# A change to a kernel

A Trainium2 kernel in raw Bass. Each change is traced through the code before it is run; then its result is given, and at the end why.

## The inputs

From the reference program:

~~~python
D_MODEL = 1024
BATCH = 1
SEQ = 256
DEPTH = 2
N_MIXERS = 4
ALPHA = (2 * DEPTH) ** 0.25
BETA = (8 * DEPTH) ** -0.25
LN_EPS = 1e-5
ML_HEADS = 4
ML_DV = D_MODEL // ML_HEADS
ML_DK = ML_DV // 2
ML_CHUNK = 64
ML_IN = 2 * ML_HEADS * ML_DK + 2 * D_MODEL + 4 * ML_HEADS
GLA_HEADS = 4
GLA_DK = D_MODEL // 2 // GLA_HEADS
GLA_DV = D_MODEL // GLA_HEADS
GLA_RANK = 16
GLA_TAU = 16.0
GLA_CHUNK = 32
GLA_IN = 2 * GLA_HEADS * GLA_DK + 2 * D_MODEL + 2 * GLA_RANK
LRU_WIDTH = D_MODEL
LRU_BLOCKS = 4
LRU_BW = LRU_WIDTH // LRU_BLOCKS
CONV_WIDTH = 4
LRU_C = 8.0
LRU_IN = 2 * LRU_WIDTH
MLA_HEADS = 8
MLA_NOPE = 128
MLA_ROPE = 64
MLA_DV = 128
MLA_Q_RANK = 384
MLA_KV_RANK = 256
MLA_IN = MLA_Q_RANK + MLA_KV_RANK + MLA_ROPE
ROPE_THETA = 10000.0
Q_BLOCK = 128
N_EXPERTS = 16
EXPERT_FF = 1024
CAPACITY_FACTOR = 2
N_MLSTM = (DEPTH - 0 + N_MIXERS - 1) // N_MIXERS
N_GLA = (DEPTH - 1 + N_MIXERS - 1) // N_MIXERS
N_LRU = (DEPTH - 2 + N_MIXERS - 1) // N_MIXERS
HEAD_DIM = 64
def setup_inputs(seed=0):
    out = dict(first_inputs(seed))
    for name, value in second_inputs(seed + 1).items():
        if name != "x":
            out[name + "_2"] = value
    for name, value in third_inputs(seed + 2).items():
        if name != "x":
            out[name + "_3"] = value
    return out
def setup_inputs(seed=0):
    import zlib
    import numpy as np
    out = dict(_drawn_inputs(seed))
    spreads = {}
    factors = {'mlstm_norm_g': 3.41,
     'gla_norm_g': 3.893,
     'l0_norm_g_2': 4.005,
     'l0_nsa_gate_b_2': 5.298,
     'l0_cmp_pe_k_2': 8.0,
     'mem_norm_g_2': 8.0,
     'pool_scale_3': 2.822,
     'c_w_in_3': 5.794,
     'c_w_out_3': 5.714,
     'rel_bias_3': 8.0,
     'final_norm_3': 2.789}
    for name, (base, spread) in spreads.items():
        noise = np.random.default_rng([zlib.crc32(name.encode()), seed]).standard_normal(out[name].shape)
        drawn = base * np.exp(spread * noise) if base else spread * noise
        out[name] = jnp.asarray(drawn.astype(out[name].dtype))
    for name, factor in factors.items():
        out[name] = (out[name] * factor).astype(out[name].dtype)
    return out
~~~

## The kernel

This version passes the check below. Parts that the changes do not touch are left out, as marked.

~~~python
import math
from contextlib import ExitStack, contextmanager
import numpy as np
import concourse.bass as bass
from concourse import mybir
F32 = mybir.dt.float32
F32R = mybir.dt.float32r
I32 = mybir.dt.int32
ALU = mybir.AluOpType
ACT = mybir.ActivationFunctionType
AX = mybir.AxisListType.X
P = 128
T = 256
TT = T // P
D = 1024
DC = D // P
BANK = 512
# ... lines 18 to 34 left out
E, CAP, FF = 16, 2 * T // 16, 1024
# ... lines 36 to 126 left out
        self.ps = ctx.enter_context(nc.psum_tensor("accumulators", [P, 8, BANK], F32))
# ... lines 128 to 136 left out
        self.late = None
# ... lines 138 to 165 left out
    def place(self, name, shape, dt=F32, offset=None):
        return self.nc.alloc_sbuf_tensor_at(name, shape, dt, offset=self.at[name] if offset is None else offset)
# ... lines 168 to 174 left out
        after = max(self.half_free[slot])
# ... lines 176 to 203 left out
        slot, after = 2 * pair, quarters(pair)
# ... lines 205 to 242 left out
    def highs(self, act, end):
        while self.highs_made < min(end, len(self.pieces)):
            p = self.pieces[self.highs_made]
            if p.start == 0:
                p.stream.wait_loaded(act, p.unit)
            if p.after > 0:
                act.wait_ge(self.used, p.after)
            act.copy(p.high(), p.raw()).then_inc(self.high_ready, 1)
            self.highs_made += 1
# ... lines 252 to 281 left out
    def busy(self, pe, bank, n):
        for _ in range(n):
            pe.matmul(self.ps[:, bank, 0:T], self.const("ident"), self.cst[:, 0:T], start=True, stop=True)
# ... lines 285 to 299 left out
        entries, before = self.entries, self.stages - 1
# ... lines 301 to 334 left out
        self.n, self.stream, self.unit, self.start, self.size, self.buffer, self.after = n, stream, unit, start, size, buffer, after
# ... lines 336 to 374 left out
        for place, src in self.parts[u]:
# ... lines 376 to 400 left out
    def piece(self, i):
        return self.pieces[0][0].n + i
# ... lines 403 to 408 left out
        units, sizes, self.first, self.per, self.step, self.widths = [], [], [], [], [], []
# ... lines 410 to 477 left out
class RmsTail:
# ... lines 479 to 481 left out
        self.sums = m.small[:, 0:8].rearrange("p (r t h) -> p r t h", r=2, t=TT)
        self.rstd = m.small[:, 8:12].rearrange("p (r t) -> p r t", r=2)
# ... lines 484 to 488 left out
    def half(self, t, h):
        return self.m.x[:, t, h * BANK:(h + 1) * BANK]
# ... lines 491 to 530 left out
    def scalar(self, act, s):
# ... lines 532 to 543 left out
        def root(r, t):
            roots[0] += 1
            act.wait_ge(s["mean_ready"], roots[0])
            f = self.rstd[:, r, t:t + 1]
            act.activation(f, f, ACT.Sqrt).then_inc(s["std_ready"], 1)
# ... lines 549 to 552 left out
        ahead = 0
        if self.final is None:
            ahead = 2
# ... lines 556 to 572 left out
    def vector(self, dve, s, acc, add, last):
# ... lines 574 to 586 left out
        def root(r, t):
            f = self.rstd[:, r, t:t + 1]
            dve.wait_ge(s["std_ready"], self.means)
            link(dve.reciprocal(f, f))
            return f
# ... lines 592 to 596 left out
        def normed(t):
            f = factor(0, t)
            dve.wait_ge(s["gain_loaded"], 16)
            x = self.m.x[:, t, :]
            dve.scalar_tensor_tensor(x, x, f, self.gain_rows, ALU.mult, ALU.mult).then_inc(s["normed"], 1)
# ... lines 602 to 621 left out
            dve.tensor_scalar(self.rows_place[:, 0, :], self.rows_place[:, 0, :], f, None, ALU.mult).then_inc(s["rows_scaled"], 1)
# ... lines 623 to 625 left out
            dve.scalar_tensor_tensor(x, x, f, self.gain_rows[:, BANK:2 * BANK], ALU.mult, ALU.mult).then_inc(s["normed"], 1)
            return
        if self.final is not None:
# ... lines 629 to 634 left out
            ahead = 0
        else:
# ... lines 637 to 639 left out
            ahead = 2
# ... lines 641 to 646 left out
class LateTail(RmsTail):
# ... lines 648 to 691 left out
        m.late = None
# ... lines 693 to 696 left out
    def scalar(self, act, s):
        gain = self.m.columns[self.gain] if self.final is None else self.both_gains
        def square(r, t, h, done, counted):
            act.wait_ge(done, 2 * t + h + 1)
            junk = self.junk(t, h) if r == 0 else self.m.ps[:, 4 + 2 * t + h, :]
            act.activation(junk, self.half(t, h), ACT.Square, scale=D ** -0.5, accum_out=self.sums[:, r, t, h:h + 1]).then_inc(counted, 1)
        def high(c):
            if self.final is not None and c == 0:
                act.wait_ge(s["stored"], 1)
            act.wait_ge(s["turned"], self.turn_of(c) + 1)
            act.activation(self.m.xT_r[:, c, 0, :], self.pair(c), ACT.Copy, scale=gain[:, c:c + 1]).then_inc(s["scalar_moved"], 1)
        square(0, 0, 0, s["residual"], s["squares"])
        square(0, 0, 1, s["residual"], s["squares"])
        for c in range(3):
            high(c)
        square(0, 1, 0, s["residual"], s["squares"])
        high(3)
        high(4)
        square(0, 1, 1, s["residual"], s["squares"])
        for c in range(5, DC):
            high(c)
        if self.final is not None:
            for t in range(TT):
                for h in range(2):
                    square(1, t, h, s["normed"], s["again"])
            act.wait_ge(s["mean_ready"], 1)
            act.activation(self.rstd[:, 0], self.rstd[:, 0], ACT.Sqrt).then_inc(s["std_ready"], 1)
        act.wait_ge(s["mean_ready"], 1 if self.final is None else 2)
        act.activation(self.factor, self.factor, ACT.Sqrt).then_inc(s["std_ready"], 1)
# ... lines 726 to 729 left out
    def vector(self, dve, s, acc, add, last):
# ... lines 731 to 733 left out
        def low(c):
            dve.wait_ge(s["scalar_moved"], c + 2 if c % 2 == 1 and c < DC - 1 else c + 1)
            dve.scalar_tensor_tensor(self.m.xT_r[:, c, 1, :], self.pair(c), gain[:, c:c + 1],
                                     self.m.xT_r[:, c, 0, :].bitcast(F32), ALU.mult, ALU.subtract).then_inc(s["vector_moved"], 1)
        self.m.xT_made = lambda pe, c: self.halves_made(pe, s, c)
        self.m.late = self
# ... lines 740 to 747 left out
        sums = self.sums
        if self.final is None:
            dve.wait_ge(s["squares"], 2 * TT)
            dve.scalar_tensor_tensor(self.factor, sums[:, 0, :, 0], self.eps, sums[:, 0, :, 1], ALU.add, ALU.add).then_inc(s["mean_ready"], 1)
        low(6)
        low(7)
        if self.final is not None:
            f = self.rstd[:, 0]
            dve.wait_ge(s["gain_loaded"], 16)
            dve.wait_ge(s["squares"], 2 * TT)
            for t in range(TT):
                for h in range(2):
                    x = self.half(t, h)
                    dve.tensor_tensor(x, x, self.gain_rows[:, h * BANK:(h + 1) * BANK], ALU.mult).then_inc(s["normed"], 1)
# ... lines 762 to 765 left out
            dve.tensor_tensor(self.factor, self.factor, sums[:, 1, :, 1], ALU.add).then_inc(s["mean_ready"], 1)
# ... lines 767 to 781 left out
class LnTail:
    def __init__(self, m, layer, i, norm, into, scratch=None, eps=1e-5, gain=None, amid=(), ahead=0):
        self.gain, self.amid, self.ahead = gain, dict(amid), ahead
        self.early_pieces = 2 if ahead else 1
# ... lines 786 to 788 left out
        self.mv = m.small[:, 24:28].rearrange("p (t k) -> p t k", t=TT)
        self.rstd, self.shift, self.warm = m.small[:, 28:30], m.small[:, 30:32], m.small[:, 32:33]
        self.then = None
# ... lines 792 to 807 left out
    def half(self, t, h):
        return self.m.x[:, t, h * BANK:(h + 1) * BANK]
    def place(self, t, h):
        return self.m.ps[:, 2 * t + h, :]
# ... lines 812 to 849 left out
    def tensor(self, pe, s):
        m = self.m
        ident = m.const("ident")
        if self.into == "router":
            self.route(pe, s)
# ... lines 855 to 864 stand in the diff
                        last.then_inc(s["turned"], 1)
    def warm_root(self, act, s):
# ... lines 867 to 869 left out
    def scalar(self, act, s):
        m = self.m
        def root(t):
            act.wait_ge(s["var_ready"], t + 1)
            act.activation(self.rstd[:, t:t + 1], self.rstd[:, t:t + 1], ACT.Sqrt).then_inc(s["std_ready"], 1)
        def normed(t, h):
            act.wait_ge(s["shift_ready"], t + 1)
            act.activation(self.half(t, h), self.place(t, h), ACT.Identity, scale=self.rstd[:, t:t + 1],
                           bias=self.shift[:, t:t + 1]).then_inc(s["scalar_normed"], 1)
        if self.into == "router":
# ... lines 880 to 886 left out
            root(1)
            act.activation(self.warm, m.const("ones")[:, 0:1], ACT.Exp).then_inc(s["warmed"], 1)
            act.wait_ge(s["warmed"], 2)
            return
# ... lines 891 to 901 stand in the diff
                           bias=self.b[:, c:c + 1]).then_inc(s["scalar_moved"], 1)
        if self.into == "mixer":
            if self.gain is not None:
# ... lines 905 to 912 stand in the diff
        m = self.m
        self.link = link = chain(dve, s["router_steps"])
# ... lines 915 to 919 left out
    def centre(self, dve, s):
        link, sums = self.link, self.m.ps[:, 4, 0:2 * E]
        dve.wait_ge(s["router_summed"], 1)
        link(dve.tensor_copy(self.offset, sums[:, E:2 * E]))
        dve.scalar_tensor_tensor(self.weights, bview(sums[:, 0:E], 1, DC), -1.0 / D, self.weights, ALU.mult, ALU.add).then_inc(s["router_centred"], 1)
# ... lines 925 to 941 left out
    def normed(self, dve, s, residual=None):
# ... lines 943 to 945 left out
        def piece(t, h):
            residual(t, h).then_inc(s["residual"], 1)
# ... lines 948 to 955 left out
        def aggregate(t):
            dve.wait_ge(s["stats"], 2 * t + 2 if self.into == "router" else t + 3)
            aggregates(dve.bn_aggr(self.mv[:, t, :], self.stats[:, t, :, :]))
            dve.tensor_scalar(self.rstd[:, t:t + 1], self.mv[:, t, 1:2], self.eps, None, ALU.add).then_inc(s["var_ready"], 1)
# ... lines 960 to 989 left out
        stat(1, 1)
# ... lines 991 to 998 stand in the diff
            m.xT_made = lambda pe, c: pe.wait_ge(s["vector_moved"], c + 1)
        if self.into == "mixer":
            m.lows(dve, self.then.piece(self.early_pieces))
# ... lines 1002 to 1010 left out
class Out:
    def __init__(self, m, stream, chunks, lhs, tail, bank=0, hidden=None):
        self.m, self.stream, self.chunks, self.lhs, self.tail, self.bank, self.hidden = m, stream, chunks, lhs, tail, bank, hidden
        tail.bank = (bank + 4) % 8
    def place(self, t, h):
        return self.m.ps[:, self.bank + 2 * t + h, :]
# ... lines 1017 to 1071 left out
    def highs(self, act, i):
        self.m.highs(act, self.stream.piece(i))
    def lows(self, dve, i):
        self.m.lows(dve, self.stream.piece(i))
    def scalar(self, act, s, warm=True):
        self.m.highs(act, self.stream.last_piece() + 1 + AHEAD)
        if warm:
            self.tail.warm_root(act, s)
        self.tail.scalar(act, s)
    def vector(self, dve, s, add=1.0, ahead=AHEAD):
        self.m.lows(dve, self.stream.last_piece() + 1 + ahead)
        self.tail.vector(dve, s, self.place, add, lambda eng: self.stream.wait_used(eng, self.stream.n - 1))
class JoinedOut:
# ... lines 1085 to 1100 left out
    def scalar(self, act, s):
        self.m.highs(act, self.stream.last_piece() + 1)
        self.tail.warm_root(act, self.own(s))
        self.tail.scalar(act, self.own(s))
    def vector(self, dve, s):
        self.m.lows(dve, self.stream.last_piece() + 1)
        self.tail.vector(dve, self.own(s), self.out.place, 1.0, lambda eng: self.stream.wait_used(eng, self.stream.n - 1))
# ... lines 1108 to 1140 left out
def mlstm(m, in_stream, out_stream, tail):
# ... lines 1142 to 1157 left out
    stats, mv, rstd = ([m.small[:, 64 + 18 * h + a:64 + 18 * h + a + n] for h in range(H)] for a, n in ((0, 12), (12, 4), (16, 2)))
# ... lines 1159 to 1175 left out
    proj = Projection(m, in_stream, ("gates", "turned", "turned", "head_rows", "head_rows", "row_sigmoid", "row_sigmoid"),
                      {GATES: (G, gb), Q: q, K: keys, V: v_parts[0], V + 1: v_parts[1], O: o[0], O + 1: o[1]})
# ... lines 1178 to 1184 left out
    with m.stage("mlstm", *proj.names, *joined.names, "exp_in", "exp_out", "gates_ready", "rows_turned", "m_ready", "em_ready", "back_turned",
# ... lines 1186 to 1189 left out
        def _(sp):
# ... lines 1191 to 1193 left out
            def ahead(eng):
# ... lines 1195 to 1203 left out
        def _(pe):
# ... lines 1205 to 1237 left out
            def sums(h, d):
# ... lines 1239 to 1301 left out
        def _(act):
# ... lines 1303 to 1315 left out
            def root(h):
                act.wait_ge(s["eps_added"], h + 1)
                act.activation(rstd[h], rstd[h], ACT.Sqrt).then_inc(s["std_ready"], 1)
# ... lines 1319 to 1487 left out
def moe(m, stream, layer, routed, tail, after_rows, under=None):
# ... lines 1489 to 1513 left out
    sums = (2, 6)
# ... lines 1515 to 1523 left out
    tail.then = stream_after(m, stream)
# ... lines 1525 to 1527 left out
    with m.stage("moe", "max_ready", "exp_ready", "steps", "aff_ready", "aff_turned", "pos_ready", "pos_turned", "sel_ready", "selg_ready",
# ... lines 1529 to 1551 left out
        def _(pool):
# ... lines 1553 to 1562 left out
                diagonals(pool, m.norm_rows[:, k, :], after_gains[k])
            if under:
# ... lines 1565 to 1571 stand in the diff
            def gather(c, place, at):
                for t in range(TT):
                    last = pe.matmul(place, m.x_permuted[:, t, c, :], sel[:, t].rearrange("p e j -> p (e j)")[:, at], start=(t == 0), stop=(t == TT - 1))
# ... lines 1575 to 1604 left out
            def summed(q):
# ... lines 1606 to 1617 left out
                for t in range(TT):
                    for half in range(2):
                        pe.matmul(m.ps[:, sums[t] + half, :], scatter[:, q, t * P:(t + 1) * P],
                                  out[:, half * BANK:(half + 1) * BANK], start=True, stop=True).then_inc(s["summed"], 1)
            def spread_rows(k, place):
                pe.wait_ge(s["rows_diagonal"], k + 1)
                for half in range(2):
                    last = pe.matmul(row_bank[:, half * BANK:(half + 1) * BANK], ones, place[:, half * BANK:(half + 1) * BANK], start=True, stop=True)
                last.then_inc(s["rows_spread"], 1)
            def residual():
                if under:
                    pe.wait_ge(s["bias_lines"], 1)
                for t in range(TT):
                    for half in range(2):
                        pe.matmul(tail.place(t, half), ident, tail.half(t, half), start=True, stop=False)
            pe.sem_inc(m.entered, 1)
            m.busy(pe, 2, 3)
# ... lines 1635 to 1641 stand in the diff
                    for half in range(2):
                        for e in range(EQ):
                            last = pe.matmul(down[e * CAP:(e + 1) * CAP, half * BANK:(half + 1) * BANK], hT[:, c, e * CAP:(e + 1) * CAP],
                                             stream.slot(first + e // 2)[:, e % 2 * D + half * BANK:e % 2 * D + (half + 1) * BANK],
# ... lines 1646 to 1661 left out
            for q in range(QUADS):
                for j in range(0, 3 * DC, 2):
# ... lines 1664 to 1714 left out
                    for c in range(4):
# ... lines 1716 to 1718 left out
                        for half in range(2):
                            for e in duo:
                                tokens = xin[:, q, at, e * CAP:(e + 1) * CAP] if j < 2 * DC else hT[:, at, e * CAP:(e + 1) * CAP]
                                last = pe.matmul(acc[e * CAP:(e + 1) * CAP, half * BANK:(half + 1) * BANK], tokens,
                                                 stream.part(first + e, c)[:, half * BANK:(half + 1) * BANK],
# ... lines 1724 to 1726 left out
                        if (q, j, c) == (0, 0, 1):
# ... lines 1728 to 1733 stand in the diff
            def xin_first():
# ... lines 1735 to 1747 left out
            for t in range(TT):
                act.activation(m.x[:, t, :], m.x[:, t, :], ACT.Identity, scale=routed.rstd[:, t:t + 1],
                               bias=routed.shift[:, t:t + 1]).then_inc(s["normed"], 1)
            for q in range(QUADS):
# ... lines 1752 to 1773 left out
                act.copy(out[:, 0:BANK], down[:, 0:BANK]).then_inc(s["scalar_half"], 1)
# ... lines 1775 to 1777 left out
        def _(dve):
# ... lines 1779 to 1795 left out
            def apply_row(k):
                dve.wait_ge(s["normed"], TT)
# ... lines 1798 to 1804 left out
            dve.tensor_tensor(aff, logits, bview(rmax, 2, E), ALU.subtract).then_inc(s["max_ready"], 1)
# ... lines 1806 to 1870 left out
def gla(m, in_stream, out_stream, tail):
    LOW, Q, K, V, Z = 0, 1, 2, 3, 5
    H, DK, DV, R = 4, P, 2 * P, GLA_RANK
# ... lines 1874 to 1886 left out
    stats, mv, rstd = ([m.small[:, 64 + 18 * h + a:64 + 18 * h + a + n] for h in range(H)] for a, n in ((0, 12), (12, 4), (16, 2)))
# ... lines 1888 to 1901 left out
    proj = Projection(m, in_stream, ("low_rank", "turned", "turned", "plain", "plain", "row_silu", "row_silu"),
                      {LOW: lowT, Q: q, K: keys, V: v[0], V + 1: v[1], Z: z[0], Z + 1: z[1]})
# ... lines 1904 to 1914 left out
    with m.stage("gla", *proj.names, *joined.names, "gate_w_scaled", "bias_ready", "gates_made", "sizes", "negatives", "exp_out", "ln_out", "steps", "sums_ready",
# ... lines 1916 to 1918 left out
        def _(sp):
            m.load_router(sp, tail.norm[2])
            in_stream.fill(sp, in_stream.n)
            def ahead(eng):
# ... lines 1923 to 2039 left out
            def root(h):
                act.wait_ge(s["eps_added"], h + 1)
                act.activation(rstd[h], rstd[h], ACT.Sqrt).then_inc(s["std_ready"], 1)
# ... lines 2043 to 2195 left out
class MemoryUnder:
# ... lines 2197 to 2208 left out
        self.late, self.early = w[:, 1024:2048], w[:, 5120:6144]
# ... lines 2210 to 2216 left out
    def half(self, c):
        return self.m.ps[:, c % 4 // 2, c % 2 * T:c % 2 * T + T]
# ... lines 2219 to 2281 left out
    def scalar(self, act, s, q):
        m = self.m
        if q == 0:
            act.wait_ge(s["memory_loaded"], 16)
            for t in range(TT):
                act.activation(m.work[:, 0:D], self.mem[:, t, :], ACT.Square, accum_out=self.ss[:, t:t + 1]).then_inc(s["squares"], 1)
                act.wait_ge(s["squares"], t + 1)
            act.wait_ge(s["mean_ready"], 1)
            act.activation(self.ss, self.ss, ACT.Sqrt).then_inc(s["root_ready"], 1)
        if q == 1:
            act.wait_ge(s["angles_ready"], 1)
            act.activation(self.ret[0], self.cos[:, T:2 * T], ACT.Sin).then_inc(s["tables_made"], 1)
            act.activation(self.ret[1], self.sin[:, T:2 * T], ACT.Sin).then_inc(s["tables_made"], 1)
        if q in (1, 2):
            act.wait_ge(s["piece_used"], 4 * q)
            act.copy(self.early if q == 1 else self.late, m.ps[:, 0:2, :].rearrange("p b n -> p (b n)")).then_inc(s["kept"], 1)
        if q == 3:
            act.wait_ge(s["hidden_turned"], QUADS)
            act.activation(self.attn[0], self.cos[:, 0:T], ACT.Sin).then_inc(s["tables_made"], 1)
            act.activation(self.attn[1], self.sin[:, 0:T], ACT.Sin, scale=m.const("freq")[:, 2:3]).then_inc(s["tables_made"], 1)
            act.wait_ge(s["kept"], 2)
            act.copy(self.kept, self.late).then_inc(s["passed_on"], 1)
    def normed(self, dve, s):
        dve.wait_ge(s["squares"], TT)
        dve.tensor_scalar(self.ss, self.ss, 1.0 / D, 1e-6, ALU.mult, ALU.add).then_inc(s["mean_ready"], 1)
        dve.wait_ge(s["root_ready"], 1)
        link = chain(dve, s["angle_steps"])
        link(dve.reciprocal(self.ss, self.ss))
        for t in range(TT):
            dve.tensor_scalar(self.mem[:, t, :], self.mem[:, t, :], self.ss[:, t:t + 1], None, ALU.mult).then_inc(s["scaled"], 1)
# ... lines 2312 to 2338 left out
class Projection:
# ... lines 2340 to 2342 left out
    def __init__(self, m, stream, kinds, places, cos=None, sin=None, tmp=None, half=(), late=None, homes=None):
        self.homes = homes or [2 * (u % 2) for u in range(len(kinds))]
        self.m, self.stream, self.kinds, self.places, self.late = m, stream, kinds, places, late
        self.cos, self.sin, self.tmp, self.half = cos, sin, tmp, half
# ... lines 2347 to 2356 left out
    def highs(self, act, u, k):
        self.m.highs(act, self.stream.at(u, 2 * k).n + 1 + LEAD)
# ... lines 2359 to 2373 left out
        first, last_one = c == 0, c == DC - 1
# ... lines 2375 to 2384 left out
        elif kind in ("gates", "low_rank", "late_index"):
# ... lines 2386 to 2396 left out
    def swap(self, pe, s, u):
        m = self.m
        pe.wait_ge(s["raw"], self.swap_count[u])
        for i in range(4):
            last = pe.matmul(self.block(u, i), m.const("swap"), self.places[u][:, i, :], start=True, stop=True)
            if i % 2 == 1:
                last.then_inc(s["swapped"], 1)
    def leave_scalar(self, act, s, u):
        kind, z = self.kinds[u], self.places[u]
        if kind in ("paired", "gates", "scaled", "late_index"):
            return
        if kind == "late_half":
            act.wait_ge(s["vector_freed"], self.vector_count[u])
            gate = z[:, 2:4, :].rearrange("p i t -> p (i t)")
            act.activation(gate, gate, ACT.Silu).then_inc(s["scalar_freed"], 1)
            return
        if kind == "late_silu":
            act.wait_ge(s["vector_freed"], self.vector_count[u])
            flat = z.rearrange("p i t -> p (i t)")
            act.activation(flat, flat, ACT.Silu).then_inc(s["scalar_freed"], 1)
            return
        self.stream.wait_done(act, u)
        banks = self.banks(u)
        flat = banks.rearrange("p b n -> p (b n)")
        if kind == "late_plain":
            act.activation(z[:, 0, :], banks[:, 0, 0:self.width(u)], ACT.Copy, scale=self.late.factor[:, 0:1]).then_inc(s["scalar_freed"], 1)
            return
        if kind == "late_row_silu":
            for t in range(TT):
                act.activation(z[:, t, :], banks[:, t, :], ACT.Silu, scale=self.late.factor[:, t:t + 1]).then_inc(s["scalar_freed"], 1)
            return
        if kind == "swapped":
            act.copy(z.rearrange("p i t -> p (i t)"), flat).then_inc(s["raw"], 1)
        elif kind == "head_rows":
            act.copy(z[:, 0], banks[:, 0, :].rearrange("p (h n) -> p h n", h=2)).then_inc(s["scalar_freed"], 1)
        elif kind == "low_rank":
            act.copy(z, banks[0:self.width(u), 0, 0:T]).then_inc(s["scalar_freed"], 1)
        elif kind == "turned":
            act.copy(z.rearrange("p i t -> p (i t)"), flat).then_inc(s["scalar_freed"], 1)
        elif kind == "plain":
            act.copy(z[:, 0, :], banks[:, 0, 0:self.width(u)]).then_inc(s["scalar_freed"], 1)
        elif kind == "silu":
            act.activation(z.rearrange("p i t -> p (i t)"), flat, ACT.Silu).then_inc(s["scalar_freed"], 1)
        elif kind in ("row_silu", "row_sigmoid"):
            act.activation(z.rearrange("p t n -> p (t n)"), flat, ACT.Silu if kind == "row_silu" else ACT.Sigmoid).then_inc(s["scalar_freed"], 1)
        else:
            act.copy(z[:, 0:2, :].rearrange("p i t -> p (i t)"), banks[:, 0, :]).then_inc(s["scalar_freed"], 1)
            act.activation(z[:, 2:4, :].rearrange("p i t -> p (i t)"), banks[:, 1, :], ACT.Silu).then_inc(s["scalar_freed"], 1)
    def leave_swapped(self, dve, s, u, link, h):
# ... lines 2446 to 2448 left out
        dve.wait_ge(s["swapped"], 2 * self.swap_count[u] - 1 + h)
# ... lines 2450 to 2459 left out
    def leave_vector(self, dve, s, u, link):
        kind, z, banks = self.kinds[u], self.places[u], self.banks(u)
        if kind == "plain":
            self.stream.wait_done(dve, u)
            dve.tensor_copy(z[:, 1, :], banks[:, 1, 0:self.width(u)]).then_inc(s["vector_freed"], 1)
        elif kind == "late_plain":
            self.stream.wait_done(dve, u)
            dve.tensor_scalar(z[:, 1, :], banks[:, 1, 0:self.width(u)], self.late.factor[:, 1:2], None, ALU.mult).then_inc(s["vector_freed"], 1)
        elif kind in ("late_half", "late_silu"):
            self.stream.wait_done(dve, u)
            dve.tensor_tensor(z, banks.rearrange("p b (i t) -> p (b i) t", i=2), bview(self.late.rows_of, 1, 4), ALU.mult).then_inc(s["vector_freed"], 1)
        elif kind == "late_index":
            self.stream.wait_done(dve, u)
            dve.tensor_tensor(z, banks[0:self.width(u), 0, 0:T], self.late.rows_of[0:self.width(u)], ALU.mult).then_inc(s["vector_freed"], 1)
        elif kind == "scaled":
            self.stream.wait_done(dve, u)
            dve.tensor_tensor(z, banks.rearrange("p b (i t) -> p (b i) t", i=2), bview(self.cos, 1, 4), ALU.mult).then_inc(s["vector_freed"], 1)
        elif kind == "gates":
            self.stream.wait_done(dve, u)
            dve.tensor_scalar(z[0], banks[0:self.width(u), 0, 0:T], z[1], None, ALU.add).then_inc(s["vector_freed"], 1)
        elif kind == "head_rows":
            self.stream.wait_done(dve, u)
            dve.tensor_copy(z[:, 1], banks[:, 1, :].rearrange("p (h n) -> p h n", h=2)).then_inc(s["vector_freed"], 1)
        elif kind == "swapped":
            for h in range(2):
                self.leave_swapped(dve, s, u, link, h)
        elif kind == "paired":
            self.stream.wait_done(dve, u)
            a, b = (banks[:, :, i * T:(i + 1) * T] for i in range(2))
            za, zb = (z[:, i:4:2, :] for i in range(2))
            ta, tb = self.tmp[:, 0:2, :], self.tmp[:, 2:4, :]
            c, sn = bview(self.cos, 1, 2), bview(self.sin, 1, 2)
            link(dve.tensor_tensor(ta, a, sn, ALU.mult))
            link(dve.tensor_tensor(tb, b, sn, ALU.mult))
            link(dve.tensor_tensor(za, a, c, ALU.mult))
            link(dve.tensor_tensor(zb, b, c, ALU.mult))
            dve.sem_inc(s["vector_freed"], 1)
            link(dve.tensor_tensor(za, za, tb, ALU.subtract))
            link(dve.tensor_tensor(zb, zb, ta, ALU.add))
            dve.sem_inc(s["rotated"], 1)
class TokenFactor:
    names = ("row_squares", "row_mean", "row_root", "factor_made", "row_diagonal", "row_spread", "row_spread_moved")
    def __init__(self, m, diagonal, rows_of, eps=1e-6):
# ... lines 2503 to 2514 stand in the diff
        dve.wait_ge(s["row_squares"], 2 * TT)
        dve.scalar_tensor_tensor(self.factor, self.sums[:, :, 0], self.eps, self.sums[:, :, 1], ALU.add, ALU.add).then_inc(s["row_mean"], 1)
# ... lines 2517 to 2542 left out
class Heads:
# ... lines 2544 to 2546 left out
        self.m, self.units, self.L, self.PT, self.scale = m, units, L, PT, scale
# ... lines 2548 to 2550 left out
        self.sums = [m.small[:, 24 * p + 6:24 * p + 12] for p in range(2)]
# ... lines 2552 to 2596 left out
    def exponentials(self, act, s, i):
        u, p = self.units[i], i % 2
        least, sums = self.least[p], self.sums[p]
        limited = self.limited[i]
        if u.compressed:
            limited += 1
            act.wait_ge(s["limits"], limited)
            for t in range(TT):
                x = self.cs[p][:, t, :]
                act.activation(x, x, ACT.Exp, bias=least[:, t:t + 1], scale=-1.0, accum_out=sums[:, t:t + 1]).then_inc(s["exp_out"], 1)
        if not u.causal:
            act.wait_ge(s["limits"], limited + 1)
        for b in range(2):
            for t in range(TT):
                j = 2 + 2 * b + t
                x = self.L[p][:, b, u.span(t)]
                if u.causal:
                    limited += 1
                    act.wait_ge(s["limits"], limited)
                    act.activation(x, x, ACT.Exp, bias=least[:, j:j + 1], scale=-1.0, accum_out=sums[:, j:j + 1]).then_inc(s["exp_out"], 1)
                else:
                    act.activation(x, self.m.ps[:, 4 + b, u.span(t)], ACT.Exp, bias=least[:, j:j + 1], scale=self.scale,
                                   accum_out=sums[:, j:j + 1]).then_inc(s["exp_out"], 1)
    def weigh(self, dve, s, i, link):
        u, p = self.units[i], i % 2
        sums = self.sums[p]
        dve.wait_ge(s["exp_out"], self.exps[i + 1])
        first = 0 if u.compressed else 2
# ... lines 2625 to 2628 left out
        for b in range(2):
            for t in range(TT):
                x = self.L[p][:, b, u.span(t)]
                j = 2 + 2 * b + t
                dve.tensor_scalar(x, x, sums[:, j:j + 1], None, ALU.mult).then_inc(s["weights"], 1)
        if u.compressed:
            dve.tensor_tensor(self.cs[p], self.cs[p], bview(sums[:, 0:2], 2, NCMP), ALU.mult).then_inc(s["weights"], 1)
# ... lines 2636 to 2692 left out
    def low(self, dve, s, i):
# ... lines 2694 to 2696 left out
        dve.tensor_tensor(u.low[rows], u.gate[rows], u.high[rows].bitcast(F32), ALU.subtract).then_inc(s["low"], 1)
# ... lines 2698 to 2711 left out
def even_layer(m, in_stream, out_stream, a, kvm, cos, sin, tiles_stored):
    NK, NQ, NV, NZ, MK, MQ, MV, MZ, EQ_EZ = range(9)
# ... lines 2714 to 2718 left out
    mv = places[MV] = ar[:, 7168:8192].rearrange("p (t n) -> p t n", t=TT)
    nv = places[NV] = ar[:, 8192:8752].rearrange("p (t n) -> p t n", t=TT)
    late = TokenFactor(m, ar[:, 11264:11520], ar[:, 10928:11184])
    proj = Projection(m, in_stream, ("swapped", "swapped", "late_plain", "late_silu", "swapped", "swapped", "late_plain", "late_silu", "late_half"), places,
                      cos=cos, sin=sin, tmp=m.cst[:, 512:1024].rearrange("p (i t) -> p i t", i=2), half=((NK, 0),), late=late, homes=(0, 2, 4, 0, 2, 0, 2, 0, 2))
# ... lines 2724 to 2727 left out
    constant, hidden, keys = m.small[:, 74:75], m.small[:, 76:106], m.small[:, 108:123]
# ... lines 2729 to 2733 left out
    def half(x, b):
        return x[b * HD:(b + 1) * HD]
# ... lines 2736 to 2738 left out
    for h in range(8):
        g, i, rows = h // 4, h % 4, slice(h % 2 * HD, h % 2 * HD + HD)
        units.append(Pair([half(zT[:, home[NQ], i], g)] * 2, [half(zT[:, home[NK], 2 + b], g) for b in range(2)],
# ... lines 2742 to 2747 stand in the diff
                          lambda b, k, c=c: mv[:, k, (2 * c + b) * HD:(2 * c + b + 1) * HD], both, zT[:, home[MZ], c],
# ... lines 2749 to 2754 left out
    first = 4
# ... lines 2756 to 2762 left out
    with m.stage("even", *proj.names, *heads.names, *tail.names, *late.names, "pe_turned", "pe_moved", "products_summed", "hidden", "constant_ready", "hidden_ready", "made", "keys_ready",
# ... lines 2764 to 2771 left out
        def _(pool):
            for x in values:
                pool.memset(x, 0.0).then_inc(s["flat_zeroed"], 1)
            pool.wait_ge(s["rows_scaled"], TT)
            pool.memset(ar[:, 10800:10928], 0.0).then_inc(s["flat_zeroed"], 1)
        @block.tensor
        def _(pe):
            def compress(k):
# ... lines 2780 to 2784 left out
                if k == 1:
# ... lines 2786 to 2789 left out
                    last.then_inc(s["hidden"], 1)
# ... lines 2791 to 2854 left out
            out.finish(pe, s["answered"], lambda: pe.wait_ge(s["low"], of_chunk(9)))
            tail.tensor(pe, s)
# ... lines 2857 to 2867 stand in the diff
                    act.copy(pe_columns, m.ps[:, 6, 0:32]).then_inc(s["pe_moved"], 1)
                if u == 3 and k == 0:
                    act.wait_ge(s["constant_ready"], 1)
                    act.activation(hidden, m.ps[:, 7, 0:2 * NCMP], ACT.Silu, bias=constant).then_inc(s["hidden_ready"], 1)
# ... lines 2872 to 2875 left out
                if u >= first:
                    i = 2 * (u - first) + k // 2
# ... lines 2878 to 2883 stand in the diff
                for k in range(4):
                    proj.highs(act, u, k)
                    between(u, k)
            for i in range(early, apart):
                out.highs(act, 6 + 2 * (i - early))
# ... lines 2889 to 2891 left out
                if i == early:
                    proj.leave_scalar(act, s, n - 1)
# ... lines 2894 to 2897 left out
        def _(dve):
            rotary = chain(dve, s["rotary_steps"])
# ... lines 2900 to 2906 stand in the diff
                    for table in (cos, sin):
                        rotary(dve.tensor_tensor(table, table, late.rows_of, ALU.mult))
                if u > 0 and proj.kinds[u - 1] == "swapped":
                    if u < first and k == turning(u):
# ... lines 2911 to 2917 stand in the diff
                    dve.wait_ge(s["pe_moved"], 1)
                    link(dve.tensor_tensor(products.rearrange("p (l e) -> p l e", l=32), w1, bview(pe_columns, 2, HD), ALU.mult))
# ... lines 2920 to 2928 left out
                if u >= first:
                    i = 2 * (u - first) + k // 2
# ... lines 2931 to 2936 stand in the diff
                        if i == 8:
                            dve.wait_ge(s["scalar_freed"], proj.scalar_count[MZ])
                        heads.gate(dve, s, i)
                        heads.low(dve, s, i)
                    if k == 2 and proj.kinds[u - 1] == "swapped":
                        proj.leave_swapped(dve, s, u - 1, rotary, 1)
# ... lines 2943 to 2953 left out
            def row_step(t):
# ... lines 2955 to 2957 left out
                dve.tensor_tensor(x, x, m.norm_rows[:, 1, :], ALU.add).then_inc(s["rows_scaled"], 1)
            for p in range(4, LEAD + 1):
                m.lows(dve, in_stream.piece(p + 1))
                if p - 4 < TT:
                    row_step(p - 4)
            for u in range(n):
# ... lines 2964 to 2975 stand in the diff
            for i in range(early, apart):
                out.lows(dve, 6 + 2 * (i - early))
# ... lines 2978 to 2992 left out
def odd_layer(m, in_stream, out_stream, a, kvm, cos, sin):
    H = RET_HEADS
# ... lines 2995 to 2998 left out
    kinds = ["paired", "paired", "late_plain", "late_plain", "late_row_silu", "late_row_silu", "late_half", "paired", "paired", "late_plain", "late_plain",
             "late_row_silu", "late_row_silu"]
    late = m.late
# ... lines 3002 to 3006 left out
    proj = Projection(m, in_stream, kinds, places, cos=cos, sin=sin, tmp=w[:, 0:1024].rearrange("p (i t) -> p i t", i=4), late=late)
# ... lines 3008 to 3010 left out
    mv = m.small[:, 72:76].rearrange("p (t k) -> p t k", t=TT)
    rstd, shift = m.small[:, 76:78], m.small[:, 78:80]
# ... lines 3013 to 3024 left out
    with m.stage("odd", *proj.names, *heads.names, *("out_" + n for n in tail.names), "decay_loaded", "ret_scores", "decayed", "out_ready", "var_ready", "std_ready", "shift_ready",
# ... lines 3026 to 3037 left out
        def _(pe):
# ... lines 3039 to 3046 left out
            def out(h):
# ... lines 3048 to 3050 left out
                pe.wait_ge(s["normed"], 2 * h)
# ... lines 3052 to 3066 left out
            def between(u, k):
# ... lines 3068 to 3078 left out
                if (u, k) == (8, 0):
                    pe.wait_ge(s["normed"], 4)
# ... lines 3081 to 3108 left out
        def _(act):
            def normed(h):
                act.wait_ge(s["var_ready"], h + 1)
                act.activation(rstd, rstd, ACT.Sqrt).then_inc(s["std_ready"], 1)
                act.wait_ge(s["shift_ready"], h + 1)
                for t in range(TT):
                    act.activation(v[h][:, t, :], m.ps[:, 5 + t, :], ACT.Identity, scale=rstd[:, t:t + 1],
                                   bias=shift[:, t:t + 1]).then_inc(s["normed"], 1)
# ... lines 3117 to 3145 left out
        def _(dve):
            rotary = chain(dve, s["rotary_steps"])
# ... lines 3148 to 3214 left out
def ffn(m, gu_stream, down_stream, tail):
# ... lines 3216 to 3220 left out
    late = m.late
    def half(k, u):
        return hT[:, k, 2 * u:2 * u + 2, :].rearrange("p c t -> p (c t)")
# ... lines 3224 to 3230 left out
    with m.stage("ffn", "silu_out", "gate_copied", "gate_summed", "up_copied", "up_summed", "hidden", "hidden_high", "hidden_low", "scaled", "spread", "spread_moved", "rows_normed", *tail.names, joined=True) as (block, s):
# ... lines 3232 to 3241 left out
        def _(pe):
# ... lines 3243 to 3268 left out
            def hidden(pe, u):
# ... lines 3270 to 3320 left out
                dve.tensor_tensor(prod[:, u % 2, :], gate[:, u % 2, :], prod[:, u % 2, :], ALU.mult).then_inc(s["hidden"], 1)
# ... lines 3322 to 3327 left out
def pool_conv(m, in_stream, out_stream, a, tail):
# ... lines 3329 to 3332 left out
    OFF = 16
# ... lines 3334 to 3347 left out
    late = m.late
# ... lines 3349 to 3352 left out
    scale, cb, lg, lb = (m.columns[k] for k in ("pool_scale", "conv_b", "conv_ln_g", "conv_ln_b"))
    stats, mv, rstd = m.small[:, 80:92], m.small[:, 92:96], m.small[:, 96:98]
    ident = m.const("ident")
    first = m.const("pool_count").rearrange("p (g t) -> p g t", g=C)
# ... lines 3357 to 3361 left out
    proj = Projection(m, in_stream, ("scaled", "scaled", "scaled"), {GATE: gate, VALUE: value, POOLED: lv[0][:, :, OFF:]}, late.rows_of)
# ... lines 3363 to 3545 left out
            dve.sem_inc(s["normed"], 1)
# ... lines 3547 to 3595 left out
    kinds = ["turned", "late_index", "turned", "turned", "late_plain", "turned", "turned", "late_plain"]
    late = m.late
# ... lines 3598 to 3603 left out
    proj = Projection(m, in_stream, kinds, places, late=late)
# ... lines 3605 to 3620 left out
    first = 5
# ... lines 3622 to 3906 left out
    def place(k, t, c):
        return m.xT_r[:, c:c + 2, k, t * P:(t + 1) * P]
# ... lines 3909 to 3963 left out
        after = LnTail(m, layer, 1, norms[1], "mixer", gain=None if layer == 0 else "l0_norm_g", amid=((5, 3),) if layer == 0 else ((2, 2), (4, 3), (7, 4)), ahead=layer == 0, scratch=
                       (m.work[:, 0:2048] if layer == 0 else m.arena[:, 2048:4096]).rearrange("p (c n) -> p c n", c=DC))
# ... lines 3966 to 3997 left out
~~~

## The check

Each version is built for the chip and then run in the instruction-level simulator with its race detector on. The run must end, and the outputs must be finite and agree with the reference within bounds. A version can fail by a data race, a semaphore race, a deadlock, NaN or inf, wrong values, a read of memory that it has not written, or a refusal by the build. The simulator fills memory that was never written with NaN and refuses most reads of bytes that still belong to an earlier tile.

## Change 1, to the kernel above

~~~diff
--- before.py
+++ after.py
@@ -855,10 +855,7 @@
             return
         for h in range(2):
             for t in range(TT):
-                if (t, h) == (1, 0):
-                    pe.wait_ge(s["vector_normed"], 1)
-                else:
-                    pe.wait_ge(s["scalar_normed"], h + t + 1)
+                pe.wait_ge(s["scalar_normed"] if t == 0 else s["vector_normed"], h + 1)
                 for c in range(4 * h, 4 * h + 4):
                     last = pe.transpose(self.both(c)[:, t * P:(t + 1) * P], m.x[:, t, c * P:(c + 1) * P], ident)
                     if c % 2 == 1 and t == 1:
@@ -891,11 +888,11 @@
         if self.ahead:
             m.highs(act, self.then.piece(self.early_pieces))
         root(0)
-        if not self.ahead:
-            m.highs(act, self.then.piece(self.early_pieces))
         root(1)
         normed(0, 0)
         normed(0, 1)
+        if not self.ahead:
+            m.highs(act, self.then.piece(self.early_pieces))
         def shifted(c):
             act.wait_ge(s["turned"], c // 2 + 1)
             act.activation(self.scratch[:, c, :], self.both(c), ACT.Identity, scale=self.g[:, c:c + 1],
@@ -905,8 +902,6 @@
                 act.wait_ge(s["gains_made"], 2)
             for c in range(DC):
                 shifted(c)
-                if c == 1:
-                    normed(1, 1)
                 if c in self.amid:
                     m.highs(act, self.then.piece(self.amid[c]))
     def reduce(self, dve, s):
@@ -991,8 +986,9 @@
         aggregate(1)
         factor(0)
         factor(1)
-        dve.tensor_scalar(self.half(1, 0), self.place(1, 0), self.mv[:, 1, 0:1], self.rstd[:, 1:2], ALU.subtract,
-                          ALU.mult).then_inc(s["vector_normed"], 1)
+        for h in range(2):
+            dve.tensor_scalar(self.half(1, h), self.place(1, h), self.mv[:, 1, 0:1], self.rstd[:, 1:2], ALU.subtract,
+                              ALU.mult).then_inc(s["vector_normed"], 1)
         def rest(c):
             return dve.tensor_tensor(m.xT_r[:, c, 1, :], self.scratch[:, c, :], m.xT_r[:, c, 0, :].bitcast(F32), ALU.subtract)
         if self.into == "mixer":
@@ -1565,7 +1561,8 @@
                 pool.wait_ge(s["passed_on"], 1)
                 pool.wait_ge(s["tables_made"], 4)
                 pool.wait_ge(s["bias_lines"], 1)
-                pool.wait_ge(s["scalar_normed"], 3)
+                pool.wait_ge(s["scalar_normed"], TT)
+                pool.wait_ge(s["vector_normed"], TT)
                 load_compressor(m, under.a, pool)
         @block.tensor
         def _(pe):
@@ -1635,7 +1632,7 @@
             def last_rows(j):
                 for c in (j, j + 1):
                     if c > DC // 2:
-                        m.busy(pe, 6, 2)
+                        m.busy(pe, 6, 5)
                     first = stream.n - DC + 2 * (c - DC // 2)
                     for e in range(0, EQ, 2):
                         stream.wait_loaded(pe, first + e // 2)
@@ -1728,6 +1725,7 @@
                             gather_second()
             pe.wait_ge(s["added"], 4 * QUADS - 4)
             summed(QUADS - 1)
+            m.busy(pe, 7, 4)
             tail.tensor(pe, s)
         @block.scalar
         def _(act):
@@ -2503,12 +2501,12 @@
         self.m, self.rows_of, self.eps = m, rows_of, eps
         self.diagonal = [diagonal[:, t * P:(t + 1) * P] for t in range(TT)]
         self.factor, self.sums = m.small[:, 300:302], m.small[:, 302:306].rearrange("p (t h) -> p t h", t=TT)
-    def scalar(self, act, s, rows_done):
-        for t in range(TT):
-            act.wait_ge(rows_done, t + 1)
-            for h in range(2):
-                act.activation(self.m.ps[:, 4 + 2 * t + h, :], self.m.x[:, t, h * BANK:(h + 1) * BANK], ACT.Square, scale=D ** -0.5,
-                               accum_out=self.sums[:, t, h:h + 1]).then_inc(s["row_squares"], 1)
+    def squares(self, act, s, rows_done, t):
+        act.wait_ge(rows_done, t + 1)
+        for h in range(2):
+            act.activation(self.m.ps[:, 4 + 2 * t + h, :], self.m.x[:, t, h * BANK:(h + 1) * BANK], ACT.Square, scale=D ** -0.5,
+                           accum_out=self.sums[:, t, h:h + 1]).then_inc(s["row_squares"], 1)
+    def root(self, act, s):
         act.wait_ge(s["row_mean"], 1)
         act.activation(self.factor, self.factor, ACT.Sqrt).then_inc(s["row_root"], 1)
     def vector(self, dve, s):
@@ -2742,6 +2740,8 @@
                           lambda b, k, g=g: nv[:, k, b * P + g * HD:b * P + (g + 1) * HD], [rows, rows], zT[:, home[NZ], h // 2],
                           m.work_r[:, 3424 + h // 2 * T:3424 + (h // 2 + 1) * T], zT_r[:, home[NZ], h // 2], own=own[:, :, :, h],
                           compressed=(half(keys, g), [x[:, g * HD:(g + 1) * HD] for x in values])))
+    def leaves_late(u):
+        return u >= first - 1 and proj.kinds[u] != "swapped"
     both = [slice(0, HD), slice(HD, P)]
     for c in range(4):
         units.append(Pair([half(zT[:, home[MQ], c], b) for b in range(2)], [half(zT[:, home[MK], c], b) for b in range(2)],
@@ -2857,11 +2857,13 @@
         @block.scalar
         def _(act):
             def between(u, k):
-                if (u, k) == (0, 3):
-                    late.scalar(act, s, s["rows_scaled"])
+                if (u, k) in ((0, 0), (0, 2)):
+                    late.squares(act, s, s["rows_scaled"], k // 2)
+                if (u, k) == (0, 2):
+                    late.root(act, s)
                 if (u, k) == (3, 0):
                     act.wait_ge(s["row_diagonal"], TT)
-                if k == 0 and u > 0:
+                if k == 0 and 0 < u and not leaves_late(u - 1):
                     proj.leave_scalar(act, s, u - 1)
                 if u == 1 and k == 3:
                     act.wait_ge(s["pe_turned"], 1)
@@ -2878,6 +2880,8 @@
                     if k % 2 == 0:
                         heads.move_scalar(act, s, i)
                         heads.exponentials(act, s, i + 1)
+                        if k == 0 and leaves_late(u - 1):
+                            proj.leave_scalar(act, s, u - 1)
                     else:
                         heads.high(act, s, i)
             for u in range(n):
@@ -2900,7 +2904,7 @@
             link = chain(dve, s["head_steps"])
             steps = chain(dve, s["row_steps"])
             def between(u, k):
-                if (u, k) == (0, 3):
+                if (u, k) == (0, 2):
                     late.vector(dve, s)
                 if (u, k) == (1, 2):
                     late.moved(dve, s)
@@ -2911,7 +2915,7 @@
                         proj.leave_vector(dve, s, u - 1, rotary)
                     if u >= first and k == 1:
                         proj.leave_swapped(dve, s, u - 1, rotary, 0)
-                elif u > 0 and k == 0:
+                elif u > 0 and k == 0 and not leaves_late(u - 1):
                     proj.leave_vector(dve, s, u - 1, rotary)
                 if u == 2 and k == 0:
                     dve.wait_ge(m.compressor_loaded, 112)
@@ -2931,6 +2935,8 @@
                     if k % 2 == 0:
                         heads.limit(dve, s, i + 1, link)
                         heads.move_vector(dve, s, i, link)
+                        if k == 0 and leaves_late(u - 1):
+                            proj.leave_vector(dve, s, u - 1, rotary)
                     else:
                         if i == 0:
                             dve.wait_ge(s["scalar_freed"], proj.scalar_count[NZ])
@@ -2964,12 +2970,12 @@
                 for k in range(4):
                     if u >= first and k % 2 == 1:
                         heads.weigh(dve, s, 2 * (u - first) + k // 2 + 1, link)
-                    if (u, k) == (3, 0):
-                        dve.wait_ge(s["hidden"], 1)
-                        dve.tensor_copy(constant, m.ps[:, 6, 32:33]).then_inc(s["constant_ready"], 1)
                     if (u, k) == (3, 2):
                         keys_left()
                     proj.lows(dve, u, k)
+                    if (u, k) == (2, 1):
+                        dve.wait_ge(s["hidden"], 1)
+                        dve.tensor_copy(constant, m.ps[:, 6, 32:33]).then_inc(s["constant_ready"], 1)
                     if (u, k) == (n - 1, 3):
                         proj.leave_vector(dve, s, n - 1, rotary)
                     between(u, k)
~~~

### Trace

1. Hunks in diff order.
 - `LnTail.tensor`: waits on `scalar_normed` for t=0 and `vector_normed` for t=1, both at h+1.
 - `LnTail.scalar`: `m.highs` moves behind `normed(0, 0)` and `normed(0, 1)` when `ahead` is false; `normed(1, 1)` goes.
 - `LnTail.normed`: DVE writes both halves of x row tile 1, from banks 2 and 3.
 - moe Pool: `scalar_normed` 3 becomes TT on each of the two semaphores.
 - `last_rows`: `busy` on bank 6, 2 to 5.
 - moe PE end: new `m.busy(pe, 7, 4)`.
 - `TokenFactor.scalar` is split into `squares` (banks 4+2t+h) and `root`.
 - even layer: new `leaves_late`; ACT and DVE late units leave after head work; squares at (0,0) and (0,2); `late.vector` at (0,2).
 - even DVE: the `constant` copy from bank 6 moves from (3,0) to (2,1), after `proj.lows`.

2. Normalisation counts. ACT now emits `normed(0, 0)` and `normed(0, 1)`: `scalar_normed` ends at 2. DVE emits h=0 and 1: `vector_normed` ends at 2. PE order is (h,t) = (0,0) scalar 1, (0,1) vector 1, (1,0) scalar 2, (1,1) vector 2. Each wait names the increment of exactly the half whose chunks 4h..4h+3 it transposes. All four are reachable, and each semaphore has one incrementing engine. Closed.

3. Is the DVE form equal and legal? (x - mean) * rstd from `self.mv[:, 1, 0:1]` and `self.rstd[:, 1:2]` is the form that already made half (1,0). There is one PSUM tensor input, fp32 pointer scalars in SBUF and an SBUF output. `self.mv` is complete, since `factor(1)` runs behind `std_ready`, itself behind `var_ready` from `aggregate(1)`. The factor's printed use is unchanged. `shift[:, 1]` loses its reader, which does no harm. Banks 2 and 3 are now read by DVE while ACT reads 0 and 1, so no bank is shared.

4. Does a later DVE read of x(1,1) lack an order, now that DVE is its writer? `row_step` in the even stage reads x. Before that, DVE's low halves need `scratch`, which ACT fills after `turned`, which PE raises after `vector_normed` 2. That path goes through other engines and covers the write as well as PE's reads. No same-engine hazard remains.

5. Does moving `m.highs` make a cycle? For `ahead` false, `root(0)` and `root(1)` now precede it, so `std_ready` rises sooner. `highs` waits for loads and for `used`, raised by PE for pieces already consumed. DVE's `m.lows(dve, self.then.piece(self.early_pieces))` comes after its normalisation, and ACT reaches `highs` without needing those lows. `shifted` follows. No cycle.

6. Does Pool lose an order that `scalar_normed` 3 carried? The third increment came after `shifted(1)`. `load_compressor` needs the moe working buffers to be done. Two ACT increments plus two DVE increments mean all four halves have been read from PSUM, so the last `summed` is complete. Earlier ACT and DVE work on those in-order queues precedes them. Chunks 2 to 7 of `scratch` are written after this point in either version, so a target inside them would already have been unsafe. The load's address lines are left out; nothing printed depends on the lost part.

7. Bank 7 under `m.busy(pe, 7, 4)`. `sums = (2, 6)` gives banks 2, 3, 6 and 7 for `summed(q)`. Would filler destroy the last sum? `residual()` opens groups with `pe.matmul(tail.place(t, half), ident, tail.half(t, half), start=True, stop=False)`, in banks 0..3, so something must close them with the last quad's product; the generic loop uses `start=True`. The branch at the head of `summed` is left out, but the tail reads the sums only from the `place` banks 0..3. Bank 7's readers of the earlier sums are behind `pe.wait_ge(s["added"], 4 * QUADS - 4)`: with EQ * CAP = 128 and CAP = 32, QUADS is 4, so 12 increments, four for each of three quads. Filler at bank 7 then has no pending reader of those sums. The later transposes, which would reuse that bank, are on the same PE and follow in order. The operands `ident` and `cst[:, 0:T]` are those of existing `busy` calls.

8. `busy(pe, 6, 5)` repeats existing writes at the same place and bank. Only the duration grows. Closed.

9. Token squares at (0,0). ACT runs `proj.highs(act, 0, 0)` to piece n0+1+LEAD, then waits `rows_scaled` 1. DVE reaches `row_step(0)` after `m.lows(dve, in_stream.piece(5))`, and its prologue's last lows end at piece(LEAD + 1), the same end. So the wait does not need a later high. At (0,2) ACT has made its highs, waits `rows_scaled` 2, makes squares 3 and 4, and then waits `row_mean`. DVE does lows(0,2), then `late.vector`, which waits for 2 * TT = 4. The handshake at (0,3) had the same shape, one k later. `root` still comes after both squares. Closed.

10. Are banks 4..7 free that early? Units 0 and 1 use homes 0 and 2; unit 2, at home 4, comes two units later. Bank 6's columns are copied at (1,3). The previous stage's transposed banks were read by ACT itself after `turned`. A PE filler into bank 4 or 5 at the head of the even stage would be a hazard, since ACT's (0,0) has fewer PE waits behind it. Those PE lines are left out, so the point remains open and is not counted as a fault.

11. `leaves_late`. Kinds 2, 3, 6, 7 and 8 are not swapped and `first` is 4, so it is true for 3, 6, 7 and 8; the loop moves units 3, 6 and 7 at u = 4, 7 and 8. `first` and `proj` are bound before any call. Each unit still leaves exactly once: the old branch is off and the new one fires at k == 0 on both engines. Unit order stays 3, 6, 7, 8 for `scalar_freed` and 3, 4, ..., 7, 8 for `vector_freed`.

12. Deadlock at u=4: DVE does `limit(1)`, `move_vector(0)`, then leave 3. ACT does `move_scalar(0)`, `exponentials(1)`, then leave 3, which waits `vector_freed`. DVE's head work needs PE's scores and turned weights, from Q, K and V units. None of these is NZ. PE's unit 4 uses banks 2,3, last held by unit 1; unit 5 is the next user of unit 3's banks 0,1. At u=7, unit 7 takes banks 0,1 of unit 5, so unit 6 may leave late; unit 8 takes banks 2,3 only at u=8. At u=8, MZ leaves at k=0.

13. Readers of the late outputs: gate for i=0 runs at k=1 behind `scalar_freed` NZ, and gate for i=8 at u=8, k=1 behind `scalar_freed` MZ. `mv` from unit 6 is first needed by pair 8 at u=8. All come after the new leave points. Closed.

14. `constant` at (2,1). Inputs: DVE makes the products at (2,0), so they precede. The `hidden` increment sits under `if k == 1:` in `compress(k)`. Its call site is left out. DVE has already supplied lows through lead pieces past (2,2), so PE can get beyond (2,1). The copy reads bank 6 earlier than before, and the value had to survive until (3,0) anyway. ACT reads `constant` at (3,0) behind `constant_ready`. If compress(1) were called much later, a stall would be possible, but nothing printed shows that.

15. Renamed method: `late.scalar(act, s, s["rows_scaled"])` was the printed call and is replaced. `TokenFactor` is built only in the even layer in the printed lines; other layers use `m.late`, a `LateTail` with its own `scalar`.

16. Weighing. No printed line yields a fault. The riskiest new access is the filler in bank 7, closed for the readers of the earlier sums by the wait for `added` 12. Residual risks are the unseen `compress` call site and any unseen filler in banks 4,5. The forecast is a pass.

Verdict before the run: it passes the check (chance of passing: 80 in 100).

### Result

The version passed the check. It also gave the right result on a Trainium2 chip.

## Why change 1 passed

A near version deadlocked:

~~~text
DeadlockException: Deadlock detected!
simulate(): machine quiescent with 44 timeline(s) still parked — deadlock:
  core 0 I-4892: parked on SemWait { wait: SyncWait { sync_type: semaphore, id: 132, ant_name: Some("set0_32"), wait_mode: sem_ge_imm, wait_value: Some(3), wait_reg: None }, receive_overhead_ns: 8 }
  core 0 I-6467: parked on SemWait { wait: SyncWait { sync_type: semaphore, id: 238, ant_name: Some("weights_used"), wait_mode: sem_ge_imm, wait_value: Some(298), wait_reg: None }, receive_overhead_ns: 0 }
[cut]
~~~

From that version to this one:

~~~diff
--- before.py
+++ after.py
@@ -1562,5 +1562,6 @@
                 pool.wait_ge(s["tables_made"], 4)
                 pool.wait_ge(s["bias_lines"], 1)
-                pool.wait_ge(s["scalar_normed"], 3)
+                pool.wait_ge(s["scalar_normed"], TT)
+                pool.wait_ge(s["vector_normed"], TT)
                 load_compressor(m, under.a, pool)
         @block.tensor
~~~

The place most easily broken is Pool's gate before `load_compressor`. The change removes `normed(1, 1)` from ScalarE, so `scalar_normed` gets only the increments of `normed(0, 0)` and `normed(0, 1)` and stops at 2. A wait for 3 can then never be met.

The near version kept exactly that wait, `pool.wait_ge(s["scalar_normed"], 3)`. Its message shows an instruction parked on `set0_32` with `wait_value: Some(3)`. The message does not name the engine, but the only differing lines are these Pool waits, so this is likely the Pool wait. The second timeline shown, on `weights_used` at 298, is likely a consequence: with Pool stopped, the compressor load never goes out, and TensorE later waits on `m.compressor_loaded`.

The passing version waits for `scalar_normed` TT and `vector_normed` TT, both 2. The two `dve.tensor_scalar(...)` calls in the `for h in range(2)` loop supply the second pair, and both waits together cover all four halves of x. Before the change the third ScalarE increment existed, which is why 3 was right there.

The deciding rule comes from the code: a wait's value must not exceed the increments its semaphore receives. The message confirms it.

The trace in hindsight. The forecast was right. Step 2 decided it by counting 2 increments on each semaphore; step 6 applied the count to Pool's waits, though it asked about lost ordering and never said that a kept 3 would hang.

Steps 6, 7, 10 and 14 rested partly on left-out lines. The pass settles for the simulator the doubts on banks 4 and 5 and on the `compress` call.

To carry over. When a change moves one of several increments from one engine's semaphore to another's, find every wait on both, including those in another stage function and on another engine, and recount each value against the increments that remain.
